# A change to a kernel

A Trainium2 kernel in raw Bass. Each change is traced through the code before it is run; then its result is given, and at the end why.

## The inputs

From the reference program:

~~~python
D_MODEL = 2048
BATCH = 1
SEQ = 512
DEPTH = 1
CHUNK = 64
Q_BLOCK = 128
EPS = 1e-6
ATT_HEADS = 8
ATT_KV_HEADS = 2
HEAD_DIM = 128
ATT_WIDTH = ATT_HEADS * HEAD_DIM
KV_WIDTH = ATT_KV_HEADS * HEAD_DIM
IDX_HEADS = 16
IDX_DIM = 64
INDEX_TOPK = 256
ROPE_THETA = 500000.0
ROPE_FRACTION = 4
SSM_GROUP_CH = 16
SSM_GROUPS = 32
SSM_WIDTH = SSM_GROUPS * SSM_GROUP_CH
SSM_STATE = 64
DT_MIN = 0.001
DT_MAX = 0.1
N_BRANCH = 2
SPLITS = (ATT_WIDTH, KV_WIDTH, KV_WIDTH, ATT_WIDTH,
          IDX_HEADS * IDX_DIM, IDX_DIM, IDX_HEADS,
          SSM_WIDTH, SSM_WIDTH,
          N_BRANCH * D_MODEL)
IN_WIDTH = sum(SPLITS)
kernel_name = "hybrid_dsa_s5_gated_merge"
_drawn_inputs = setup_inputs
def setup_inputs(seed: int = 0) -> dict:
    key = jax.random.key(seed)
    ks = jax.random.split(key, 20)
    f32 = jnp.float32
    def nrm(k, shape, scale):
        return jax.random.normal(k, shape, f32) * scale
    x = jax.random.normal(ks[0], (BATCH, SEQ, D_MODEL), f32)
    offset = jax.random.randint(ks[1], (BATCH, 1), 0, 4096, dtype=jnp.int32)
    positions = offset + jnp.arange(SEQ, dtype=jnp.int32)[None, :]
    g_norm = 1.0 + nrm(ks[2], (DEPTH, D_MODEL), 0.01)
    w_in = nrm(ks[3], (DEPTH, D_MODEL, IN_WIDTH), D_MODEL ** -0.5)
    b_merge = nrm(ks[4], (DEPTH, N_BRANCH * D_MODEL), 0.01)
    a_re = -0.5 + nrm(ks[5], (DEPTH, SSM_GROUPS, SSM_STATE), 0.01)
    a_im = (math.pi * jnp.arange(SSM_STATE, dtype=f32))[None, None, :] + nrm(ks[6], (DEPTH, SSM_GROUPS, SSM_STATE), 0.01)
    log_dt = jax.random.uniform(ks[7], (DEPTH, SSM_GROUPS), f32, math.log(DT_MIN), math.log(DT_MAX))
    ssm_b_re = nrm(ks[8], (DEPTH, SSM_GROUPS, SSM_STATE, SSM_GROUP_CH), (2 * SSM_GROUP_CH) ** -0.5)
    ssm_b_im = nrm(ks[9], (DEPTH, SSM_GROUPS, SSM_STATE, SSM_GROUP_CH), (2 * SSM_GROUP_CH) ** -0.5)
    ssm_c_re = nrm(ks[10], (DEPTH, SSM_GROUPS, SSM_GROUP_CH, SSM_STATE), SSM_STATE ** -0.5)
    ssm_c_im = nrm(ks[11], (DEPTH, SSM_GROUPS, SSM_GROUP_CH, SSM_STATE), SSM_STATE ** -0.5)
    ssm_d = nrm(ks[12], (DEPTH, SSM_GROUPS, SSM_GROUP_CH), 1.0)
    w_glu = nrm(ks[13], (DEPTH, SSM_WIDTH, SSM_WIDTH), SSM_WIDTH ** -0.5)
    b_glu = nrm(ks[14], (DEPTH, SSM_WIDTH), 0.01)
    w_att_out = nrm(ks[15], (DEPTH, ATT_WIDTH, D_MODEL), ATT_WIDTH ** -0.5)
    w_ssm_out = nrm(ks[16], (DEPTH, SSM_WIDTH, D_MODEL), SSM_WIDTH ** -0.5)
    w_out = nrm(ks[17], (DEPTH, D_MODEL, D_MODEL), D_MODEL ** -0.5)
    g_final = 1.0 + nrm(ks[18], (D_MODEL,), 0.01)
    return {"x": x, "positions": positions, "g_norm": g_norm, "w_in": w_in, "b_merge": b_merge,
            "a_re": a_re, "a_im": a_im, "log_dt": log_dt, "ssm_b_re": ssm_b_re, "ssm_b_im": ssm_b_im,
            "ssm_c_re": ssm_c_re, "ssm_c_im": ssm_c_im, "ssm_d": ssm_d, "w_glu": w_glu, "b_glu": b_glu,
            "w_att_out": w_att_out, "w_ssm_out": w_ssm_out, "w_out": w_out, "g_final": g_final}
def setup_inputs(seed=0):
    import zlib
    import numpy as np
    out = dict(_drawn_inputs(seed))
    spreads = {}
    factors = {'g_norm': 8.0,
     'b_merge': 42.529,
     'a_re': 64.0,
     'a_im': 48.168,
     'log_dt': 49.48,
     'ssm_b_re': 64.0,
     'ssm_b_im': 64.0,
     'ssm_c_re': 64.0,
     'ssm_c_im': 64.0,
     'b_glu': 64.0,
     'g_final': 32.297}
    for name, (base, spread) in spreads.items():
        noise = np.random.default_rng([zlib.crc32(name.encode()), seed]).standard_normal(out[name].shape)
        drawn = base * np.exp(spread * noise) if base else spread * noise
        out[name] = __import__('jax').numpy.asarray(drawn.astype(out[name].dtype))
    for name, factor in factors.items():
        out[name] = (out[name] * factor).astype(out[name].dtype)
    return out
~~~

## The kernel

This version passes the check below. Parts that the changes do not touch are left out, as marked.

~~~python
from contextlib import ExitStack
import concourse.bass as bass
import numpy as np
from concourse import mybir
F32 = mybir.dt.float32
F32R = mybir.dt.float32r
I32 = mybir.dt.int32
ALU = mybir.AluOpType
ACT = mybir.ActivationFunctionType
AX_X = mybir.AxisListType.X
P = 128
SEQ = 512
D = 2048
TOK = SEQ // P
KD = D // P
EPS = 1e-6
HEADS, KV_HEADS, HD = 8, 2, 128
ATT_W, KV_W = HEADS * HD, KV_HEADS * HD
IDX_HEADS, IDX_DIM, TOPK, CHUNK = 16, 64, 128, 64
# ... lines 20 to 22 left out
PAIRS = GROUPS // 2
QUADS = PAIRS // 4
WIDTHS = (ATT_W, KV_W, KV_W, ATT_W, IDX_HEADS * IDX_DIM, IDX_DIM, IDX_HEADS, SSM_W, SSM_W, 2 * D)
COL_Q, COL_K, COL_V, COL_AG, COL_QI, COL_KI, COL_WI, COL_U, COL_SG, COL_MERGE = (
    int(c) for c in np.cumsum((0,) + WIDTHS[:-1]))
HALF = D // 2
UNIT = 2048
SLOTS = 3
# ... lines 31 to 35 left out
INV_2PI = float(1.0 / (2.0 * np.pi))
TILES = PAIRS // 2
HALVES = SEQ // 2
# ... lines 39 to 46 stand in the diff
for _name, _n, _k in SEGMENTS:
    UNIT0[_name], TILE0[_name] = _u, _t
    _u, _t = _u + _n, _t + _n * _k
# ... lines 50 to 55 stand in the diff
        m, e = np.frexp(x)
        part = float(np.ldexp(np.round(m * 4096.0), e - 12))
        parts.append(part)
        x = x - part
    return parts
def constants():
    row = np.arange(P)
    freq = np.zeros((P, 4), np.float32)
    for dim, first, rows in ((IDX_DIM, 0, row[0:16]), (IDX_DIM, IDX_DIM, row[64:80]), (HD, 32, row[32:64])):
        half = dim // 8
# ... lines 66 to 72 left out
def hybrid_kernel(nc, x, positions, g_norm, w_in, b_merge, a_re, a_im, log_dt, b_re, b_im, c_re, c_im, d_skip,
# ... lines 74 to 78 left out
    w_out_v = w_out[0].rearrange("(k p) n -> p k n", p=P)
    x_v = x[0].rearrange("(t p) d -> t p d", p=P)
    out_v = out[0].rearrange("(t p) d -> t p d", p=P)
    with ExitStack() as ctx:
        base = -(-nc.sbuf_base // 32) * 32
        cursor = [base]
        def region(size):
            at = cursor[0]
            cursor[0] += size
            return at
        def at(name, offset, shape, dt=F32):
            return nc.alloc_sbuf_tensor_at(name, [P] + shape, dt, offset=offset)
        KB = 1024
        act_hi = at("act_hi", region(32 * KB), [KD, SEQ], F32R)
        act_lo = at("act_lo", region(32 * KB), [KD, SEQ], F32R)
        w_at = region(8 * KB * SLOTS)
# ... lines 95 to 101 stand in the diff
        small = at("small", region(960), [240])
        par = at("par", region(18 * 64), [18, PAIRS])
        rot_at = region(KB)
# ... lines 105 to 107 left out
        r1 = region(32 * KB)
        o = [r1]
        def take(name, shape, dt=F32):
            size = int(np.prod(shape)) * 4
            here = o[0]
# ... lines 113 to 130 left out
        ya = at("ya", r1, [KD, SEQ])
        r2 = region(32 * KB)
# ... lines 133 to 154 left out
        assert o[0] <= r2 + 16 * KB
        gate_s = at("gate_s", r2, [QUADS, SEQ])
        gate_glu = at("gate_glu", r2 + 8 * KB, [QUADS, SEQ])
        yb = at("yb", r2, [KD, SEQ])
# ... lines 159 to 165 stand in the diff
        score = take("score", [P * 9])
        bias0 = take("bias0", [P])
        q_odd_b = at("q_odd_b", o[0], [6, SEQ - P], F32R)
        assert o[0] + 9 * KB <= r3 + 16 * KB
# ... lines 170 to 172 left out
        s_hi = at("s_hi", r3, [QUADS, SEQ], F32R)
        s_lo = at("s_lo", r3 + 8 * KB, [QUADS, SEQ], F32R)
        o[0] = r3
        prod = take("prod", [4, 2 * HALVES])
        x_ri = take("x_ri", [2, 2, HALVES + 1])
# ... lines 178 to 183 stand in the diff
        ang = at("ang", r4, [2, SEQ])
        q_raw = at("q_raw", r4, [2, SEQ])
        assert cursor[0] <= nc.sbuf_usable_end, cursor[0]
        nc.alloc_sbuf_tensor("arena", [P, (cursor[0] - nc.sbuf_base) // 4], F32)
        wide = [ctx.enter_context(nc.psum_tensor(f"banks{2 * i}", [P, 2, 512], F32)) for i in range(4)]
        banks = [wide[i // 2][:, i % 2, :] for i in range(8)]
        stream_bank, pair_bank, turn_bank, sum_bank = banks[0:2], banks[2:4], banks[4:6], banks[6:8]
        def sem(name):
            return ctx.enter_context(nc.semaphore(name))
        raw_loaded = [sem(f"raw_loaded{i}") for i in range(SLOTS)]
        high_done, split_done = sem("high_done"), sem("split_done")
        tile_done, tile_free = sem("tile_done"), sem("tile_free")
        x_loaded = [sem(f"x_loaded{t}") for t in range(TOK)]
        ident_loaded, consts_loaded, rows_loaded, rows_ready, rows_turned, cols_ready = (
            sem(n) for n in ("ident_loaded", "consts_loaded", "rows_loaded", "rows_ready", "rows_turned", "cols_ready"))
# ... lines 199 to 205 left out
        qidx_ready, logit_done, relu_done, acc_done = (sem(n) for n in ("qidx_ready", "logit_done", "relu_done", "acc_done"))
        wv_turned, wv_ready = sem("wv_turned"), sem("wv_ready")
        qk_ready = sem("qk_ready")
        scores_done, masked, exp_done, probs_ready, p_turned, pT_ready, pv_done, att_ready = (
            sem(n) for n in ("scores_done", "masked", "exp_done", "probs_ready", "p_turned", "pT_ready", "pv_done", "att_ready"))
        a_high, a_low = sem("a_high"), sem("a_low")
        par_go, par_done = sem("par_go"), sem("par_done")
        ssm_w_ready, ssm_w_turned, c_w_done = sem("ssm_w_ready"), sem("ssm_w_turned"), sem("c_w_done")
        cb_done, cb_copied, direct_ready, b_w_done = (sem(n) for n in ("cb_done", "cb_copied", "direct_ready", "b_w_done"))
        u_moved, y_moved = ([sem(f"{n}{i}") for i in range(2)] for n in ("u_moved", "y_moved"))
        y_copied = sem("y_copied")
        bu_done, bu_used, x_ready, y_done, gelu_done = (
            sem(n) for n in ("bu_done", "bu_used", "x_ready", "y_done", "gelu_done"))
        gate_ready, gate_used = sem("gate_ready"), sem("gate_used")
# ... lines 220 to 226 stand in the diff
            for name, n, k in reversed(SEGMENTS):
                if u >= UNIT0[name]:
                    return TILE0[name] + (u - UNIT0[name] + 1) * k
            return 0
        def q_parts(h):
            i = h // 2
            return q_even[:, i, :] if h % 2 == 0 else q_odd_a[:, i, :] if i < 2 else q_odd_b[:, i - 2, :]
        def merge1_tile(j):
            return TILE0["merge1_first"] + j if j < EARLY else TILE0["merge1"] + j - EARLY
# ... lines 236 to 242 stand in the diff
        def _(sp):
            def raw(slot, k):
                return w_raw[:, slot, :].rearrange("p (k n) -> p k n", k=k)
            def load(u, k, source):
                if u >= SLOTS:
                    sp.wait_ge(tile_done, tiles_through(u - SLOTS))
                sp.dma_start(raw(u % SLOTS, k), source).then_inc(raw_loaded[u % SLOTS], 16)
            def w_in_cols(col):
                return w_in_v[:, :, col:col + P]
            sp.dma_start(xt[:, 0, :], x_v[0]).then_inc(x_loaded[0], 16)
            sp.dma_start(ident[:, :], c_ident).then_inc(ident_loaded, 16)
            for t in range(1, TOK):
                sp.dma_start(xt[:, t, :], x_v[t]).then_inc(x_loaded[t], 16)
# ... lines 256 to 267 left out
            def turn_u(T):
                i, a = T // 2, T % 2
                if T >= 2:
                    sp.wait_ge(y_done, 4 * T - 4)
                else:
                    sp.wait_ge(tile_done, TILE0["merge0"])
# ... lines 274 to 278 left out
            for n, u in enumerate([*units("merge0"), *units("ssmgate")]):
                load(u, KD, w_in_cols(COL_MERGE + P * n if n < KD else COL_SG + P * (n - KD)))
                if n == 2:
                    turn_u(0)
                    turn_u(1)
                if n >= 6 and n % 2 == 0 and n // 2 <= TILES:
# ... lines 285 to 309 stand in the diff
        def _(pool):
            for table in (rot_idx, rot_head):
                pool.memset(table[:, 0, :], 1.0).then_inc(table_set, 1)
# ... lines 313 to 315 left out
            pool.tensor_copy(row_tile[32:32 + PAIRS, :].rearrange("p (g s) -> p g s", g=2),
                             small[32:32 + PAIRS, LDT_COL:LDT_COL + 2].unsqueeze(2).to_broadcast([PAIRS, 2, STATE])).then_inc(rows_ready, 1)
# ... lines 318 to 321 left out
            pool.tensor_tensor(w_lo[:, 0, 0:n_el], w_raw[:, 0, 0:n_el], w_hi[:, 0, 0:n_el].bitcast(F32), ALU.subtract
                               ).then_inc(early_split, 1)
            pool.wait_ge(raw_loaded[1], 16)
            pool.wait_ge(early_split, 1)
# ... lines 326 to 331 stand in the diff
                n = len(terms)
                for j, (wh, wl, k) in enumerate(terms):
                    nc.tensor.matmul(out_ap, wh, x_hi[k], start=(j == 0), stop=False)
# ... lines 335 to 339 left out
            def wait_split(u):
                if u <= 1:
                    pe.wait_ge(early_split, u + 1)
                else:
                    pe.wait_ge(split_done, u - 1)
            h_hi = [act_hi[:, k, :] for k in range(KD)]
            h_lo = [act_lo[:, k, :] for k in range(KD)]
            def project(name, x_hi, x_lo, k_n):
                per = dict((s, c) for s, _, c in SEGMENTS)[name]
                n_el = per * P
                def body(u, i, between=None):
                    slot = u % SLOTS
                    wait_split(u)
                    for m in range(per):
# ... lines 354 to 359 left out
                        out_ap = stream_bank[parity][:, 0:x_hi[0].shape[-1]]
# ... lines 361 to 496 left out
            def bu_of(T):
# ... lines 498 to 502 left out
                into = [bank[:, :] for bank in (pair_bank, turn_bank)[T % 2]]
# ... lines 504 to 532 left out
            for name, hi, lo, k_n in (("glu", sh, sl, 4), ("merge1_first", h_hi, h_lo, KD), ("ssmout", sh, sl, 4),
                                      ("merge1", h_hi, h_lo, KD)):
                if name == "ssmout":
                    pe.wait_ge(g_ready, 4)
# ... lines 537 to 579 stand in the diff
            def link(ins):
                count[0] += 1
                ins.then_inc(a_step, 1)
                act.wait_ge(a_step, count[0])
            highs = [0]
            def high_through(u_last):
                for u in range(highs[0], min(u_last + 1, LAST_UNIT)):
                    if u == 1:
                        continue
                    n_el = KD * (IDX_DIM + IDX_HEADS) if u == 0 else UNIT
                    act.wait_ge(raw_loaded[u % SLOTS], 16 * (u // SLOTS + 1))
                    nc.scalar.activation(w_hi[:, u % SLOTS, 0:n_el], w_raw[:, u % SLOTS, 0:n_el], ACT.Copy).then_inc(high_done, 1)
                highs[0] = max(highs[0], u_last + 1)
            def copy_tile(t, dst, src, func=ACT.Copy, **kw):
                act.wait_ge(tile_done, t + 1)
                nc.scalar.activation(dst, src, func, **kw).then_inc(tile_free, 1)
# ... lines 596 to 625 left out
            for table, first, to, n_ in ((rot_idx, 0, 0, 32), (rot_idx, IDX_DIM, IDX_DIM, 32), (rot_head, 32, 0, 32)):
                here, there = slice(first, first + n_), slice(to, to + n_)
# ... lines 628 to 635 left out
            nc.scalar.activation(w_idx[:, :, :].rearrange("p t h -> p (t h)"), turn_bank[0][:, 0:TOK * IDX_HEADS], ACT.Copy,
                                 scale=IDX_HEADS ** -0.5).then_inc(wv_ready, 1)
# ... lines 638 to 643 left out
            for dst in [kT[:, i, :] for i in range(2)] + [vT[:, i, :] for i in range(2)] + [qT[:, i, :] for i in range(8)]:
                for item in range(ITEMS_PER_UNIT):
# ... lines 646 to 651 left out
                    nc.scalar.activation(relu[:, n % 2, 0:(b + 1) * P], pair_bank[n % 2][:, 0:(b + 1) * P], ACT.Relu,
                                         scale=IDX_DIM ** -0.5).then_inc(relu_done, 1)
# ... lines 654 to 720 left out
            for i in range(16):
# ... lines 722 to 734 left out
                if i == 10:
                    act.wait_ge(cb_done, 1)
                    act.wait_ge(direct_ready, 1)
                    for jj in range(4):
                        a, b = jj // 2, jj % 2
                        here, there = slice(32 * jj, 32 * jj + 32), slice(64 * b, 64 * b + 32)
# ... lines 741 to 786 left out
            for i in range(4):
                t = TILE0["glu"] + i
                copy_tile(t, gate_glu[:, i, :], stream_bank[t % 2][:, :], ACT.Sigmoid, bias=g_cols[:, 32 + i:33 + i])
# ... lines 790 to 799 stand in the diff
                high_through(UNIT0["merge1_first"] + j + 2)
            for i in range(KD):
                t = TILE0["ssmout"] + i
                copy_tile(t, yb[:, i, :].rearrange("p (k s) -> p s k", s=2), stream_bank[t % 2][:, :].rearrange("p (s k) -> p s k", s=2))
# ... lines 804 to 839 stand in the diff
            count = [0]
            def link(ins):
                count[0] += 1
                ins.then_inc(v_step, 1)
                dve.wait_ge(v_step, count[0])
            lows = [2]
            def low_through(u_last):
                for u in range(lows[0], min(u_last + 1, LAST_UNIT)):
                    dve.wait_ge(high_done, u)
                    v.tensor_tensor(w_lo[:, u % SLOTS, :], w_raw[:, u % SLOTS, :], w_hi[:, u % SLOTS, :].bitcast(F32), ALU.subtract
                                    ).then_inc(split_done, 1)
                lows[0] = max(lows[0], u_last + 1)
# ... lines 852 to 1118 left out
            made = make_e(0)
            low_through(UNIT0["merge0"] + 2)
            for T in range(TILES):
# ... lines 1122 to 1135 left out
                for z_ in (zr, zi):
                    for b in range(2):
                        mag2 = p_(AR)[:, 2 * T + b:2 * T + b + 1].to_broadcast([P, HALVES])
                        part = z_[:, b * HALVES:(b + 1) * HALVES]
# ... lines 1140 to 1156 left out
                if T + 1 < TILES:
                    made = make_e(T + 1)
# ... lines 1159 to 1162 left out
            def split_s(k, ready):
                link(v.tensor_copy(s_hi[:, k, :], uT[:, k, :]))
                v.tensor_tensor(s_lo[:, k, :], uT[:, k, :], s_hi[:, k, :].bitcast(F32), ALU.subtract).then_inc(ready, 1)
# ... lines 1166 to 1170 left out
            for n_, seg, gate_ in ((0, "ssmgate", gate_s), (1, "glu", gate_glu)):
                for k in range(QUADS):
                    dve.wait_ge(tile_free, TILE0[seg] + k + 1)
                    link(v.tensor_tensor(uT[:, k, :], uT[:, k, :], gate_[:, k, :], ALU.mult))
                    if seg == "ssmgate" and k >= 2:
                        low_through(UNIT0["glu"] + k - 2)
            low_through(UNIT0["merge1_first"] + 1)
            for k in range(QUADS):
# ... lines 1179 to 1232 stand in the diff
    from concourse import bacc
    from concourse.bass_utils import run_bass_kernel_spmd
    nc = bacc.Bacc("TRN2", target_bir_lowering=False, num_devices=1)
# ... lines 1236 to 1244 left out
~~~

## The check

Each version is built for the chip and then run in the instruction-level simulator with its race detector on. The run must end, and the outputs must be finite and agree with the reference within bounds. A version can fail by a data race, a semaphore race, a deadlock, NaN or inf, wrong values, a read of memory that it has not written, or a refusal by the build. The simulator fills memory that was never written with NaN and refuses most reads of bytes that still belong to an earlier tile.

## Change 1, to the kernel above

~~~diff
--- before.py
+++ after.py
@@ -39,8 +39,11 @@
 BASE = 16
 SEGMENTS = [("kidx", 1, 1), ("qidx", 8, 1), ("k", 2, 1), ("v", 2, 1), ("q", 8, 1), ("attgate", 8, 1), ("u", 4, 1),
             ("attout", 8, 2), ("merge0", 16, 1), ("ssmgate", 4, 1), ("glu", 1, 4), ("merge1_first", 2, 1),
-            ("ssmout", 4, 4), ("merge1", 14, 1), ("out", 16, 1)]
+            ("ssmout", 4, 4), ("merge1", 14, 1), ("out", 0, 1)]
 EARLY = 2
+HALF_K = KD // 2
+MERGE_ORDER = [0, 1, HALF_K, HALF_K + 1] + [k + HALF_K * i for k in range(2, HALF_K) for i in range(2)]
+RING = 4 * SLOTS
 PER_UNIT = {name: k for name, _, k in SEGMENTS}
 UNIT0, TILE0 = {}, {}
 _u = _t = 0
@@ -50,6 +53,15 @@
 ITEMS_PER_UNIT = 4
 ATT_STEPS = {("attgate", 6): range(0, 5), ("attgate", 7): range(5, 10),
              ("u", 0): range(10, 18), ("u", 1): range(18, 27), ("u", 2): range(27, 35)}
+def block_at(n):
+    half, second, k = n // (2 * HALF_K), n // HALF_K % 2, n % HALF_K
+    return half, second, k
+def quarter_at(n):
+    half, second, k = block_at(n)
+    return half * 7 * HALF_K + (3 * HALF_K + 4 * k if second else 3 * k)
+def turned_at(n):
+    half, second, k = block_at(n)
+    return half * 5 * HALF_K + (2 * HALF_K + 3 * k if second else 2 * k)
 def split12(x):
     parts = []
     for _ in range(3):
@@ -95,7 +107,9 @@
         w_raw = at("w_raw", w_at, [SLOTS, UNIT])
         w_lo = at("w_lo", w_at, [SLOTS, UNIT], F32R)
         w_hi = at("w_hi", region(8 * KB * SLOTS), [SLOTS, UNIT], F32R)
-        uT = at("uT", region(8 * KB), [QUADS, SEQ])
+        uT_at = region(8 * KB)
+        uT = at("uT", uT_at, [QUADS, SEQ])
+        g_last = at("g_last", uT_at, [D])
         ident = at("ident", region(KB // 2), [P])
         cols = at("cols", region(32), [4])
         g_cols = at("g_cols", region(160), [40])
@@ -159,7 +173,8 @@
         res = at("res", r2, [TOK, D])
         fin = at("fin", r1, [2, HALF])
         square_out = at("square_out", r1 + 8 * KB, [2, SEQ])
-        g_last = at("g_last", r1 + 16 * KB, [D])
+        ya_r = at("ya_r", r1, [KD, SEQ], F32R)
+        u2, u4 = at("u2", uT_at, [2, SEQ]), at("u4", uT_at + 4 * KB, [2, SEQ])
         r3 = region(16 * KB)
         square = at("square", r3 + 8 * KB, [D])
         o[0] = r3
@@ -178,6 +193,7 @@
         assert o[0] <= r3 + 16 * KB
         r4 = region(4 * KB)
         gate = at("gate", r4, [2, SEQ])
+        kept1 = at("kept1", r4, [2, SEQ])
         b_raw = at("b_raw", r4, [2, PAIRS, GCH])
         b_bar = at("b_bar", r4 + 2 * KB, [2, PAIRS, GCH])
         spare = at("spare", r4, [PAIRS, 2 * GCH])
@@ -220,7 +236,12 @@
         s_ready, g_ready, m_high, m_low = sem("s_ready"), sem("g_ready"), sem("m_high"), sem("m_low")
         bank_taken, squares_done, final_done, stored = (sem(n) for n in ("bank_taken", "squares_done", "final_done", "stored"))
         scale_ready, final_rest_done, first_squared, first_scaled = (sem(n) for n in ("scale_ready", "final_rest_done", "first_squared", "first_scaled"))
-        res_loaded, gf_loaded, bank_done = sem("res_loaded"), sem("gf_loaded"), sem("bank_done")
+        gf_loaded = sem("gf_loaded")
+        res_loaded = [sem(f"res_loaded{half}") for half in range(2)]
+        q_loaded = [sem(f"q_loaded{i}") for i in range(RING)]
+        sums_made, t_made, q_high, q_split, q_done = (sem(n) for n in ("sums_made", "t_made", "q_high", "q_split", "q_done"))
+        p1_saved, u2_made, u4_made, shared_added, part_ready = (
+            sem(n) for n in ("p1_saved", "u2_made", "u4_made", "shared_added", "part_ready"))
         kidx_raw, nmax_ready, bc_loaded = (sem(n) for n in ("kidx_raw", "nmax_ready", "bc_loaded"))
         block = ctx.enter_context(nc.Block())
         def tiles_through(u):
@@ -236,7 +257,19 @@
         def units(name):
             n = dict((s, c) for s, c, _ in SEGMENTS)[name]
             return range(UNIT0[name], UNIT0[name] + n)
-        LAST_UNIT = UNIT0["out"] + 16
+        LAST_UNIT = UNIT0["out"]
+        BLOCKS = 4 * HALF_K
+        LAST_ORDER = (3, 0, 1, 2)
+        SPLIT_ORDER = [(0, k) for k in range(5)] + [(0, 5), (1, 0), (1, 1), (0, 6), (1, 2), (1, 3), (0, 7), (1, 4), (1, 5), (1, 6), (1, 7)]
+        SPLIT_AT = {2: SPLIT_ORDER[5:8], 3: SPLIT_ORDER[8:11], 4: SPLIT_ORDER[11:14], 5: SPLIT_ORDER[14:16]}
+        LAST_TOKENS = (2, 0, 3, 1)
+        a_banks, b_banks, c_banks, d_banks = banks[0:2], banks[2:4], banks[4:6], banks[6:8]
+        def done_at(n, i, tb):
+            return 2 * (quarter_at(n) + i) + tb + 1
+        def ring(g):
+            return (LAST_UNIT + g // 4) % SLOTS, slice(g % 4 * 512, g % 4 * 512 + 512)
+        def sums12(k):
+            return (s_hi[:, k, :], s_lo[:, k, :]) if k < QUADS else (act_hi[:, k - QUADS, :], act_hi[:, k, :])
         N_ROWS = 108
         G_COL, LDT_COL, D_COL = 192, 208, 212
         @block.sync
@@ -285,25 +318,39 @@
                     turn_u(n // 2 - 1)
             load(UNIT0["glu"], 4, w_glu_v)
             for i, u in enumerate(units("merge1_first")):
-                load(u, KD, w_in_cols(COL_MERGE + D + P * i))
+                load(u, KD, w_in_cols(COL_MERGE + D + P * MERGE_ORDER[i]))
             for i, u in enumerate(units("ssmout")):
                 load(u, 4, w_ssm_v[:, :, SSM_W * i:SSM_W * (i + 1)])
             for i, u in enumerate(units("merge1")):
-                load(u, KD, w_in_cols(COL_MERGE + D + EARLY * P + P * i))
-            for half in range(2):
-                for c in range(8):
-                    load(UNIT0["out"] + 8 * half + c, 2, w_out_v[:, 2 * c:2 * c + 2, half * 1024:half * 1024 + 1024])
-                if half == 0:
-                    sp.wait_ge(gate_used, 2 * KD)
-                    for t in range(TOK):
-                        sp.dma_start(res[:, t, :], x_v[t]).then_inc(res_loaded, 16)
-                    sp.wait_ge(m_low, KD)
-                    sp.dma_start(g_last[:, :], g_final.rearrange("(a d) -> a d", a=1).to_broadcast([P, D])
-                                 ).then_inc(gf_loaded, 16)
-            for t in range(TOK):
-                sp.wait_ge(final_done, t + 1)
+                load(u, KD, w_in_cols(COL_MERGE + D + P * MERGE_ORDER[EARLY + i]))
+            def load_quarter(g, k, col):
+                if g < RING:
+                    sp.wait_ge(tile_done, tiles_through(LAST_UNIT - SLOTS + g // 4))
+                else:
+                    sp.wait_ge(q_done, 2 * (g - RING + 1))
+                slot, part = ring(g)
+                sp.dma_start(w_raw[:, slot, part], w_out_v[:, k, col:col + 512]).then_inc(q_loaded[g % RING], 16)
+            def load_res(half, ts):
+                for t in ts:
+                    sp.dma_start(res[:, t, half * HALF:(half + 1) * HALF], x_v[t][:, half * HALF:(half + 1) * HALF]
+                                 ).then_inc(res_loaded[half], 16)
+            for n in range(BLOCKS):
+                half, second, k = block_at(n)
+                b11, b12, b21, b22 = ((k + HALF_K * i, half * HALF + 512 * j) for i in range(2) for j in range(2))
+                for i, (kk, col) in enumerate((b11, b21, b22, b12) if second else (b11, b12, b22)):
+                    load_quarter(quarter_at(n) + i, kk, col)
+                if n == 7:
+                    sp.wait_ge(m_low, 2 * HALF_K)
+                    load_res(0, range(TOK))
+                if n == 10:
+                    load_res(1, range(TOK))
+                if n == BLOCKS - 3:
+                    sp.wait_ge(shared_added, 16)
+                    sp.dma_start(g_last[:, :], g_final.rearrange("(a d) -> a d", a=1).to_broadcast([P, D])).then_inc(gf_loaded, 16)
+            for i, t in enumerate(LAST_TOKENS):
+                sp.wait_ge(final_done, i + 1)
                 sp.dma_start(out_v[t][:, 0:HALF], res[:, t, 0:HALF]).then_inc(stored, 16)
-                sp.wait_ge(final_rest_done, t + 1)
+                sp.wait_ge(final_rest_done, i + 1)
                 sp.dma_start(out_v[t][:, HALF:D], res[:, t, HALF:D]).then_inc(stored, 16)
             sp.wait_ge(stored, 2 * 16 * TOK)
         @block.gpsimd
@@ -326,6 +373,17 @@
             pool.tensor_scalar(w_hi[:, 1, :], w_raw[:, 1, :], 1.0, 1.0, ALU.mult, ALU.mult).then_inc(early_high, 1)
             pool.wait_ge(early_high, 1)
             pool.tensor_tensor(w_lo[:, 1, :], w_raw[:, 1, :], w_hi[:, 1, :].bitcast(F32), ALU.subtract).then_inc(early_split, 1)
+            for half in range(2):
+                pool.wait_ge(res_loaded[half], 16 * TOK)
+                if half:
+                    pool.wait_ge(bank_taken, 8)
+                col = half * HALF
+                for ready, sources, into in ((p1_saved, kept1, ((0, 0),)), (u2_made, u2, ((2, 0),)), (u4_made, u4, ((0, 512), (2, 512)))):
+                    for tb in range(2):
+                        pool.wait_ge(ready, 2 * half + tb + 1)
+                        for t, c in into:
+                            part = res[:, t + tb, col + c:col + c + 512]
+                            pool.tensor_tensor(part, part, sources[:, tb, :], ALU.add).then_inc(shared_added, 1)
         @block.tensor
         def _(pe):
             def product(out_ap, terms, x_hi, x_lo, between):
@@ -537,43 +595,47 @@
                 unit = project(name, hi, lo, k_n)
                 for i, u in enumerate(units(name)):
                     unit(u, i)
-            def out_bank(half, t, n, ks):
-                for k in ks:
-                    if half == 0 and (k, t, n) == (0, 0, 0):
-                        pe.wait_ge(tile_free, TILE0["out"])
-                    if half == 1 and k == 0:
-                        pe.wait_ge(bank_taken, 2 * t + n + 1)
-                    slot = (UNIT0["out"] + 8 * half + k // 2) % SLOTS
-                    out_ap = banks[2 * t + n][:, :]
-                    m_hi, m_lo = (s_hi, s_lo) if k < QUADS else (act_hi, act_lo)
-                    mh, ml = m_hi[:, k, t * P:(t + 1) * P], m_lo[:, k, t * P:(t + 1) * P]
-                    w = slice(k % 2 * 1024 + n * 512, k % 2 * 1024 + n * 512 + 512)
-                    nc.tensor.matmul(out_ap, mh, w_hi[:, slot, w], start=(k == 0), stop=False)
-                    nc.tensor.matmul(out_ap, mh, w_lo[:, slot, w], start=False, stop=False)
-                    last = nc.tensor.matmul(out_ap, ml, w_hi[:, slot, w], start=False, stop=(k == KD - 1))
-                return last
-            for half in range(2):
-                for c in range(7 - half):
-                    wait_split(UNIT0["out"] + 8 * half + c)
-                    if half == 0:
-                        pe.wait_ge(m_low, 2 * c + 2)
-                    for k in (2 * c, 2 * c + 1):
-                        for t in (1, 2, 3, 0):
-                            for n in range(2):
-                                last = out_bank(half, t, n, (k,))
-                    last.then_inc(tile_done, 1)
+            def block_product(bank, g, m_hi, m_lo, start, stop):
+                slot, part = ring(g)
+                nc.tensor.matmul(bank[:, :], m_hi, w_hi[:, slot, part], start=start, stop=False)
+                nc.tensor.matmul(bank[:, :], m_hi, w_lo[:, slot, part], start=False, stop=False)
+                return nc.tensor.matmul(bank[:, :], m_lo, w_hi[:, slot, part], start=False, stop=stop)
+            def first_pass(n, i, tb):
+                half, _, k = block_at(n)
+                hi, lo = sums12(k)
+                this, that = slice(tb * P, tb * P + P), slice((2 + tb) * P, (2 + tb) * P + P)
+                bank, m_hi, m_lo = ((a_banks, ya_r[:, k, that], ya_r[:, k, this]), (c_banks, hi[:, this], lo[:, this]),
+                                    (b_banks, hi[:, that], lo[:, that]))[i]
+                if half == 1 and k == 0:
+                    pe.wait_ge(bank_taken, (4, 6, 8)[i])
+                return block_product(bank[tb], quarter_at(n) + i, m_hi, m_lo, k == 0, k == HALF_K - 1)
+            def second_pass(n, i, tb):
+                half, _, k = block_at(n)
+                this, that = slice(tb * P, tb * P + P), slice((2 + tb) * P, (2 + tb) * P + P)
+                row = HALF_K + k
+                bank, m_hi, m_lo = ((d_banks, act_hi[:, row, that], ya_r[:, row, that]), (a_banks, act_hi[:, row, this], ya_r[:, row, this]),
+                                    (c_banks, act_lo[:, k, that], act_lo[:, row, that]), (b_banks, act_lo[:, k, this], act_lo[:, row, this]))[i]
+                if k == 0:
+                    if i == 0 and half == 1:
+                        pe.wait_ge(bank_taken, 2)
+                    if i >= 1:
+                        pe.wait_ge((p1_saved, u4_made, u2_made)[i - 1], 2 * half + 2)
+                return block_product(bank[tb], quarter_at(n) + i, m_hi, m_lo, k == 0, k == HALF_K - 1)
+            for n in range(BLOCKS - 2):
+                half, second, k = block_at(n)
+                if n == 0:
+                    pe.wait_ge(tile_free, TILE0["out"])
                 if half == 0:
-                    wait_split(UNIT0["out"] + 7)
-                    pe.wait_ge(m_low, KD)
-                    for t in range(TOK):
-                        for n in range(2):
-                            last = out_bank(half, t, n, (14, 15))
-                            last.then_inc(bank_done if (t, n) != (TOK - 1, 1) else tile_done, 1)
-                else:
-                    wait_split(LAST_UNIT - 1)
-                    for t in range(TOK):
-                        for n in range(2):
-                            out_bank(half, t, n, range(12, KD)).then_inc(bank_done, 1)
+                    pe.wait_ge(m_low, SPLIT_ORDER.index((second, k)) + 1)
+                for i in range(4 if second else 3):
+                    pe.wait_ge(q_split, quarter_at(n) + i + 1)
+                    for tb in range(2):
+                        (second_pass if second else first_pass)(n, i, tb).then_inc(q_done, 1)
+            for tb in range(2):
+                for n in (BLOCKS - 2, BLOCKS - 1):
+                    pe.wait_ge(q_split, quarter_at(n) + 4)
+                    for i in LAST_ORDER:
+                        second_pass(n, i, tb).then_inc(q_done, 1)
         @block.scalar
         def _(act):
             count = [0]
@@ -790,10 +852,27 @@
             def merge1_gate(j):
                 act.wait_ge(gate_used, KD + j - 1)
                 t = merge1_tile(j)
-                copy_tile(t, gate[:, j % 2, :], stream_bank[t % 2][:, :], ACT.Sigmoid, bias=g_cols[:, 16 + j:17 + j])
-            def high_of_merge(k):
-                act.wait_ge(gate_used, KD + k + 1)
-                nc.scalar.activation((s_hi if k < QUADS else act_hi)[:, k, :], ya[:, k, :], ACT.Copy).then_inc(m_high, 1)
+                copy_tile(t, gate[:, j % 2, :], stream_bank[t % 2][:, :], ACT.Sigmoid,
+                          bias=g_cols[:, 16 + MERGE_ORDER[j]:17 + MERGE_ORDER[j]])
+            def high_of_first(k):
+                act.wait_ge(sums_made, 2 * k + 2)
+                nc.scalar.activation(ya_r[:, k, HALVES:SEQ], ya[:, k, 0:HALVES], ACT.Copy)
+                nc.scalar.activation(sums12(k)[0], yb[:, k, :], ACT.Copy).then_inc(m_high, 1)
+            def high_of_second(k):
+                row = HALF_K + k
+                nc.scalar.activation(act_hi[:, row, :], ya[:, row, :], ACT.Copy)
+                nc.scalar.activation(act_lo[:, k, :], yb[:, row, :], ACT.Copy).then_inc(m_high, 1)
+            def high_of_quarters(n):
+                second = block_at(n)[1]
+                for i in range(4 if second else 3):
+                    g = quarter_at(n) + i
+                    slot, part = ring(g)
+                    made = ((3, 0, 0, 1) if second else (0, 1, 2))[i]
+                    if made:
+                        act.wait_ge(t_made, turned_at(n) + made)
+                    else:
+                        act.wait_ge(q_loaded[g % RING], 16 * (g // RING + 1))
+                    nc.scalar.activation(w_hi[:, slot, part], w_raw[:, slot, part], ACT.Copy).then_inc(q_high, 1)
             high_through(UNIT0["glu"] + 2)
             for j in range(EARLY):
                 merge1_gate(j)
@@ -804,36 +883,55 @@
                 if i % 4 == 2:
                     high_through(UNIT0["ssmout"] + i // 4 + 2)
             for j in range(EARLY, KD):
+                if j == KD - 1:
+                    high_of_quarters(0)
+                    high_of_quarters(1)
                 merge1_gate(j)
                 high_through(UNIT0["merge1"] + j - EARLY + 2)
-                if 8 <= j < 8 + QUADS:
-                    high_of_merge(j - 8)
-            act.wait_ge(tile_done, TILE0["out"])
-            for k in range(QUADS, KD):
-                high_of_merge(k)
-            high_through(UNIT0["out"] + 9)
-            act.wait_ge(first_scaled, TOK)
-            for t in range(TOK):
-                for c in range(2):
-                    act.wait_ge(bank_taken, 2 * t + c + 1)
-                    if t or c:
-                        act.wait_ge(first_squared, 2 * t + c)
-                    nc.scalar.activation(square_out[:, 0, :], res[:, t, c * 512:c * 512 + 512], ACT.Square,
-                                         accum_out=small[:, 160 + 4 * t + c:161 + 4 * t + c]).then_inc(first_squared, 1)
+                if j in (5, 7, 9, 11):
+                    high_of_first((j - 5) // 2)
+            high_of_first(4)
+            def scale_half(i):
+                t = LAST_TOKENS[i]
+                act.wait_ge(scale_ready, i + 1)
+                nc.scalar.activation(res[:, t, HALF:D], fin[:, i % 2, :], ACT.Copy, scale=small[:, 188 + t:189 + t]
+                                     ).then_inc(final_rest_done, 1)
+            def square_of(t, n, col):
+                return nc.scalar.activation(square_out[:, 0, :], res[:, t, n * 512:n * 512 + 512], ACT.Square, accum_out=small[:, col:col + 1])
+            for n in range(2, BLOCKS):
+                half, second, k = block_at(n)
+                high_of_quarters(n)
+                for which, kk in SPLIT_AT.get(n, ()):
+                    (high_of_first, high_of_second)[which](kk)
+                if second and k == 1:
+                    if half:
+                        act.wait_ge(shared_added, 8)
+                    for tb in range(2):
+                        act.wait_ge(q_done, done_at(n - 2, 0, tb))
+                        nc.scalar.activation(kept1[:, tb, :], a_banks[tb][:, :], ACT.Copy).then_inc(p1_saved, 1)
+                if half and second and 2 <= k <= 5:
+                    if k == 2:
+                        act.wait_ge(first_scaled, TOK)
+                        act.wait_ge(bank_taken, 8)
+                    t = k - 2
+                    for c in range(2):
+                        if t or c:
+                            act.wait_ge(first_squared, 2 * t + c)
+                        square_of(t, c, 160 + 4 * t + c).then_inc(first_squared, 1)
             act.wait_ge(first_squared, 2 * TOK)
-            high_through(LAST_UNIT - 1)
-            for t in range(TOK):
-                act.wait_ge(bank_taken, 8 + 2 * t + 1)
-                link(nc.scalar.activation(square_out[:, 0, :], res[:, t, HALF:HALF + 512], ACT.Square, accum_out=small[:, 162 + 4 * t:163 + 4 * t]))
+            for i, t in enumerate(LAST_TOKENS):
+                order = (3, 2) if t >= 2 else (2, 3)
+                act.wait_ge(part_ready, 2 * i + 1)
+                link(square_of(t, order[0], 162 + 4 * t))
                 link(nc.scalar.activation(square_out[:, 1, 0:4], small[:, 160 + 4 * t:164 + 4 * t], ACT.Copy, scale=1.0 / D,
                                           accum_out=small[:, 180 + t:181 + t]))
-                act.wait_ge(bank_taken, 8 + 2 * t + 2)
-                link(nc.scalar.activation(square_out[:, 0, :], res[:, t, HALF + 512:D], ACT.Square, accum_out=small[:, 176 + t:177 + t]))
+                act.wait_ge(part_ready, 2 * i + 2)
+                link(square_of(t, order[1], 176 + t))
                 nc.scalar.activation(small[:, 184 + t:185 + t], small[:, 176 + t:177 + t], ACT.Sqrt, bias=small[:, 180 + t:181 + t],
                                      scale=1.0 / D).then_inc(squares_done, 1)
-                act.wait_ge(scale_ready, t + 1)
-                nc.scalar.activation(res[:, t, HALF:D], fin[:, t % 2, :], ACT.Copy, scale=small[:, 188 + t:189 + t]
-                                     ).then_inc(final_rest_done, 1)
+                if i:
+                    scale_half(i - 1)
+            scale_half(TOK - 1)
         @block.vector
         def _(dve):
             v = nc.vector
@@ -1179,54 +1277,161 @@
                 split_s(k, g_ready)
             low_through(UNIT0["ssmout"] + 1)
             dve.wait_ge(gate_used, KD)
-            def low_of_merge(k):
-                m_hi, m_lo = (s_hi, s_lo) if k < QUADS else (act_hi, act_lo)
-                dve.wait_ge(m_high, k + 1)
-                v.tensor_tensor(m_lo[:, k, :], ya[:, k, :], m_hi[:, k, :].bitcast(F32), ALU.subtract).then_inc(m_low, 1)
-            for j in range(KD):
-                dve.wait_ge(tile_free, TILE0["ssmout"] + j + 1 if j < EARLY else merge1_tile(j) + 1)
-                g_ = gate[:, j % 2, :]
-                link(v.tensor_tensor(g_, g_, yb[:, j, :], ALU.mult))
-                v.tensor_tensor(ya[:, j, :], ya[:, j, :], g_, ALU.add).then_inc(gate_used, 1)
-                if 9 <= j < 9 + QUADS:
-                    low_of_merge(j - 9)
-                low_through(UNIT0["merge1"] + 1 if j == EARLY - 1 else UNIT0["merge1"] + j - EARLY + 2 if j >= EARLY else 0)
-            for k in range(QUADS, KD):
-                low_of_merge(k)
-            def add_bank(half, t, n):
-                part = res[:, t, half * HALF + n * 512:half * HALF + n * 512 + 512]
-                v.tensor_tensor(part, banks[2 * t + n][:, :], part, ALU.add).then_inc(bank_taken, 1)
-            low_through(UNIT0["out"] + 7)
+            def sums_of(k):
+                a11, a21, a12, a22 = (ya[:, k + HALF_K * j, HALVES * i:HALVES * i + HALVES] for j in range(2) for i in range(2))
+                s1, s2, s3, s4 = (yb[:, k + HALF_K * j, HALVES * i:HALVES * i + HALVES] for j in range(2) for i in range(2))
+                v.tensor_tensor(s3, a11, a21, ALU.subtract)
+                link(v.tensor_tensor(s1, a21, a22, ALU.add))
+                v.tensor_tensor(s2, s1, a11, ALU.subtract).then_inc(sums_made, 1)
+                dve.wait_ge(sums_made, 2 * k + 1)
+                v.tensor_tensor(s4, a12, s2, ALU.subtract).then_inc(sums_made, 1)
+            def low_of_first(k):
+                hi, lo = sums12(k)
+                dve.wait_ge(m_high, SPLIT_ORDER.index((0, k)) + 1)
+                v.tensor_tensor(ya_r[:, k, 0:HALVES], ya[:, k, 0:HALVES], ya_r[:, k, HALVES:SEQ].bitcast(F32), ALU.subtract)
+                v.tensor_tensor(lo, yb[:, k, :], hi.bitcast(F32), ALU.subtract).then_inc(m_low, 1)
+            def low_of_second(k):
+                row = HALF_K + k
+                dve.wait_ge(sums_made, 2 * k + 2)
+                dve.wait_ge(m_high, SPLIT_ORDER.index((1, k)) + 1)
+                v.tensor_tensor(ya_r[:, row, :], ya[:, row, :], act_hi[:, row, :].bitcast(F32), ALU.subtract)
+                v.tensor_tensor(act_lo[:, row, :], yb[:, row, :], act_lo[:, k, :].bitcast(F32), ALU.subtract).then_inc(m_low, 1)
+            def turned(n):
+                second = block_at(n)[1]
+                g, t0 = quarter_at(n), turned_at(n)
+                w = [w_raw[:, ring(g + i)[0], ring(g + i)[1]] for i in range(4 if second else 3)]
+                def loaded(i):
+                    dve.wait_ge(q_loaded[(g + i) % RING], 16 * ((g + i) // RING + 1))
+                if second:
+                    b11, b21, b22, b12 = w
+                    loaded(2)
+                    loaded(3)
+                    v.tensor_tensor(b12, b22, b12, ALU.subtract).then_inc(t_made, 1)
+                    loaded(0)
+                    dve.wait_ge(t_made, t0 + 1)
+                    v.tensor_tensor(b11, b11, b12, ALU.add).then_inc(t_made, 1)
+                    loaded(1)
+                    dve.wait_ge(t_made, t0 + 2)
+                    v.tensor_tensor(b11, b21, b11, ALU.subtract).then_inc(t_made, 1)
+                else:
+                    b11, b12, b22 = w
+                    loaded(0)
+                    loaded(1)
+                    v.tensor_tensor(b12, b12, b11, ALU.subtract).then_inc(t_made, 1)
+                    loaded(2)
+                    dve.wait_ge(t_made, t0 + 1)
+                    v.tensor_tensor(b22, b22, b12, ALU.subtract).then_inc(t_made, 1)
+            def low_of_quarters(n):
+                for i in range(4 if block_at(n)[1] else 3):
+                    g = quarter_at(n) + i
+                    slot, part = ring(g)
+                    dve.wait_ge(q_high, g + 1)
+                    v.tensor_tensor(w_lo[:, slot, part], w_raw[:, slot, part], w_hi[:, slot, part].bitcast(F32), ALU.subtract
+                                    ).then_inc(q_split, 1)
             for t in range(TOK):
                 v.memset(small[:, 163 + 4 * t:164 + 4 * t], EPS * D).then_inc(first_scaled, 1)
-            dve.wait_ge(res_loaded, 16 * TOK)
-            dve.wait_ge(gf_loaded, 16)
-            low_through(UNIT0["out"] + 9)
-            for t in range(TOK):
-                for n in range(2):
-                    if (t, n) == (TOK - 1, 1):
-                        dve.wait_ge(tile_done, TILE0["out"] + 8)
-                    else:
-                        dve.wait_ge(bank_done, 2 * t + n + 1)
-                    add_bank(0, t, n)
-            dve.wait_ge(first_squared, 2 * TOK)
-            for t in range(TOK):
-                v.tensor_tensor(res[:, t, 0:HALF], res[:, t, 0:HALF], g_last[:, 0:HALF], ALU.mult).then_inc(first_scaled, 1)
-            low_through(LAST_UNIT - 1)
-            for t in range(TOK):
-                if t >= 2:
-                    dve.wait_ge(final_rest_done, t - 1)
-                for n in range(2):
-                    dve.wait_ge(bank_done, 7 + 2 * t + n + 1)
-                    add_bank(1, t, n)
-                    dve.wait_ge(bank_taken, 8 + 2 * t + n + 1)
-                    here = slice(HALF + n * 512, HALF + n * 512 + 512)
-                    link(v.tensor_tensor(fin[:, t % 2, n * 512:n * 512 + 512], res[:, t, here], g_last[:, here], ALU.mult))
-                dve.wait_ge(squares_done, t + 1)
+            for j in range(KD):
+                k = MERGE_ORDER[j]
+                if j == KD - 1:
+                    for n in range(2):
+                        turned(n)
+                        low_of_quarters(n)
+                dve.wait_ge(tile_free, TILE0["ssmout"] + k + 1 if j < EARLY else merge1_tile(j) + 1)
+                g_ = gate[:, j % 2, :]
+                link(v.tensor_tensor(g_, g_, yb[:, k, :], ALU.mult))
+                v.tensor_tensor(ya[:, k, :], ya[:, k, :], g_, ALU.add).then_inc(gate_used, 1)
+                if j == EARLY or j % 2 == 1 and j > EARLY:
+                    dve.wait_ge(gate_used, KD + j + 1)
+                    sums_of(j // 2 - (j == EARLY))
+                if j in (6, 8, 10, 12):
+                    low_of_first((j - 6) // 2)
+                low_through(UNIT0["merge1"] + 1 if j == EARLY - 1 else UNIT0["merge1"] + j - EARLY + 2 if j >= EARLY else 0)
+            low_of_first(4)
+            turned(2)
+            def add_part(t, col, bank):
+                part = res[:, t, col:col + 512]
+                return v.tensor_tensor(part, bank[:, :], part, ALU.add)
+            def mix(half):
+                n = 2 * HALF_K * half + HALF_K - 1
+                if half:
+                    dve.wait_ge(shared_added, 8)
+                for tb in range(2):
+                    dve.wait_ge(q_done, done_at(n, 2, tb))
+                    dve.wait_ge(p1_saved, 2 * half + tb + 1)
+                    v.tensor_tensor(u2[:, tb, :], b_banks[tb][:, :], kept1[:, tb, :], ALU.add).then_inc(u2_made, 1)
+                for tb in range(2):
+                    dve.wait_ge(u2_made, 2 * half + tb + 1)
+                    v.tensor_tensor(u4[:, tb, :], c_banks[tb][:, :], u2[:, tb, :], ALU.add).then_inc(u4_made, 1)
+            def take_first_half():
+                n = 2 * HALF_K - 1
+                dve.wait_ge(shared_added, 8)
+                for i, t0, col, bank in ((0, 2, 0, d_banks), (1, 0, 0, a_banks), (2, 0, 512, c_banks)):
+                    for tb in range(2):
+                        dve.wait_ge(q_done, done_at(n, i, tb))
+                        add_part(t0 + tb, col, bank[tb]).then_inc(bank_taken, 1)
+                for tb in range(2):
+                    dve.wait_ge(q_done, done_at(n, 3, tb))
+                    add_part(2 + tb, 512, b_banks[tb])
+                    dve.wait_ge(bank_taken, tb + 1)
+                    add_part(2 + tb, 0, b_banks[tb]).then_inc(bank_taken, 1)
+            for n in range(2, BLOCKS):
+                half, second, k = block_at(n)
+                low_of_quarters(n)
+                for which, kk in SPLIT_AT.get(n, ()):
+                    (low_of_first, low_of_second)[which](kk)
+                if second and k == 1:
+                    mix(half)
+                if n == 2 * HALF_K + 1:
+                    take_first_half()
+                if n >= BLOCKS - 2:
+                    dve.wait_ge(gf_loaded, 16)
+                    dve.wait_ge(first_squared, 2 * TOK)
+                    for t in (2 * (n - BLOCKS + 2), 2 * (n - BLOCKS + 2) + 1):
+                        v.tensor_tensor(res[:, t, 0:HALF], res[:, t, 0:HALF], g_last[:, 0:HALF], ALU.mult).then_inc(first_scaled, 1)
+                if n + 1 < BLOCKS:
+                    turned(n + 1)
+            def last_bank(tb, i):
+                dve.wait_ge(q_done, 2 * quarter_at(BLOCKS - 2) + 8 * tb + 4 + LAST_ORDER.index(i) + 1)
+                return (d_banks, a_banks, c_banks, b_banks)[i][tb]
+            def multiplied(i, t, col):
+                here = slice(col, col + 512)
+                link(v.tensor_tensor(fin[:, i % 2, col - HALF:col - HALF + 512], res[:, t, here], g_last[:, here], ALU.mult))
+            def late_tokens(tb):
+                t, i = 2 + tb, 2 * tb
+                if tb:
+                    dve.wait_ge(final_rest_done, i - 1)
+                bank = last_bank(tb, 3)
+                add_part(t, HALF + 512, bank).then_inc(part_ready, 1)
+                link(add_part(t, HALF, bank))
+                dve.wait_ge(part_ready, 2 * i + 1)
+                multiplied(i, t, HALF + 512)
+                add_part(t, HALF, last_bank(tb, 0)).then_inc(part_ready, 1)
+                dve.wait_ge(part_ready, 2 * i + 2)
+                multiplied(i, t, HALF)
+            def early_tokens(tb):
+                t, i = tb, 2 * tb + 1
+                if tb:
+                    dve.wait_ge(final_rest_done, i - 1)
+                for c, b in ((0, 1), (1, 2)):
+                    add_part(t, HALF + 512 * c, last_bank(tb, b)).then_inc(part_ready, 1)
+                    dve.wait_ge(part_ready, 2 * i + c + 1)
+                    multiplied(i, t, HALF + 512 * c)
+            def finish(i):
+                t = LAST_TOKENS[i]
+                dve.wait_ge(squares_done, i + 1)
                 v.reciprocal(small[:, 188 + t:189 + t], small[:, 184 + t:185 + t]).then_inc(scale_ready, 1)
-                dve.wait_ge(scale_ready, t + 1)
+                dve.wait_ge(scale_ready, i + 1)
                 dve.wait_ge(first_scaled, 2 * TOK)
                 v.tensor_scalar(res[:, t, 0:HALF], res[:, t, 0:HALF], small[:, 188 + t:189 + t], None, ALU.mult).then_inc(final_done, 1)
+            dve.wait_ge(shared_added, 16)
+            late_tokens(0)
+            early_tokens(0)
+            finish(0)
+            late_tokens(1)
+            finish(1)
+            early_tokens(1)
+            finish(2)
+            finish(3)
 _INS = ["x", "positions", "g_norm", "w_in", "b_merge", "a_re", "a_im", "log_dt", "ssm_b_re", "ssm_b_im", "ssm_c_re",
         "ssm_c_im", "ssm_d", "w_glu", "b_glu", "w_att_out", "w_ssm_out", "w_out", "g_final"]
 def kernel(**inputs):
~~~

### Trace

1. The hunks, in order.
- Constants: the "out" segment goes to 0 units. `HALF_K` = 8, `RING` = 12, and `MERGE_ORDER` = 0,1,8,9,2,10,3,11,...,7,15. `quarter_at` and `turned_at` are new.
- Memory: `g_last` moves onto `uT`, and the new `u2` and `u4` are placed there. `ya_r` is an F32R tensor placed on the bytes of `ya`. `kept1` lies on `gate`.
- Semaphores: `res_loaded` per half, twelve `q_loaded`, and the q_*, t_made, sums_made, u2/u4 and part_ready counters.
- SP: 512-column quarter loads, two res loads, a later `g_last` load, and stores in `LAST_TOKENS` order.
- Pool: adds `kept1`, `u2` and `u4` into `res`.
- PE: seven block products on four bank pairs.
- ACT: splits, quarter highs, `kept1`, squares.
- DVE: sums, lows, `turned`, `mix`, and the tail.

2. Algebra. `sums_of` gives s1=a21+a22, s2=s1-a11, s3=a11-a21, s4=a12-s2. First-type blocks turn b12 into t1=b12-b11 and b22 into t2=b22-t1. Second-type blocks turn b12 into t3=b22-b12 and b11 into b21-(b11+t3), which is -t4. The products are p1 in a, p5=s1·t1 in c, p6=s2·t2 in b, then -p4 in d, p2 in a, p3=s4·b22 in c and p7=s3·t3 in b. `mix` makes u2=p1+p6 and u4=u2+p5. The outputs are c11=p1+p2, c12=u4+p3, c21=u2+p7-p4 and c22=u4+p7. Pool puts `kept1` on tokens 0-1 col 0, `u2` on tokens 2-3 col 0, and `u4` on col 512 of both. `take_first_half` adds d, a, c, and b twice, at the matching places. The signs and places agree.

3. Operand halves. `ya_r[:, k, HALVES:SEQ]` receives the high of a11 over a21. Is a21 still needed? Only s1 and s3 read it, and `act.wait_ge(sums_made, 2 * k + 2)` follows both. `first_pass` takes the high from `that` and the low from `this`, as written. For k≥4, `sums12` uses `act_hi[0..3]` for highs and `act_hi[4..7]` for lows; the second type uses `act_hi[8..15]`, `act_lo[k]` and `act_lo[8+k]`. These are disjoint. `high_of_first(4)` comes after `merge1_gate(15)`, whose `tile_done` wait covers the last reader of the old `act_hi`.

4. Merge order. At j=2 k=8 is merged and `sums_of(0)` runs; j=3 runs sums 1, j=5 sums 2 (k=2,10), j=15 sums 7. `dve.wait_ge(gate_used, KD + j + 1)` holds the reads until the `ya` write has landed. ACT takes high 0 at j=5, and DVE low 0 at j=6 with m_high≥1. `SPLIT_ORDER` has 16 entries; the slices 5:8, 8:11, 11:14 and 14:16 on both engines cover the rest. Loads and `g_cols` both use `MERGE_ORDER`.

5. The early quarters at j=15. g=0..3 wait for unit LAST-3, and g=4,5 for LAST-2, the j=14 tile. Can PE finish that tile while ACT and DVE sit in quarters? Its split was issued by j=13 on both engines, and its bank was freed by the j=12 copy. It can.

6. Ring. `w_raw` and `w_lo` share `w_at`, so a low destroys the raw quarter. Does `turned` need a destroyed one? `turned(n)` precedes `low_of_quarters(n)`, and other blocks use other quarters. The low waits `q_high`, so ACT has read. Reload g waits `2 * (g - RING + 1)`, which is both tb products of g-12. g=12 needs 2, and g=111 needs 200, met after block 28 (quarters 96-99), before the reordered last two blocks. ACT's `made` = (3,0,0,1) and (0,1,2) match the `t_made` order, and each of these values implies that the quarter's load landed.

7. Semaphore counts. `quarter_at`: n=7→21, 8→24, 15→52, 16→56, 31→108. `turned_at`: 8→16, 16→40. These match 3/4 quarters and 2/3 turns per block. The waits on `q_loaded` are 16 per lap, and the next lap is gated by `q_done`, so no later load can fill an earlier wait.

8. Deadlock at block 8. PE i=1 waits `p1_saved` 2, which ACT gives in n=9 after `high_of_quarters(9)`. Load 31 needs q_done 40, quarter 19, in block 6. DVE reaches `mix` before `turned(10)`. In half 1, load 87 needs 152, quarter 75 in block 22; `p1_saved` 4 follows. At block 16 PE waits `bank_taken` 4, 6 and 8; DVE gives them at n=17, whose load 61 needs only 100. At n=7 SP waits m_low 16, reached at DVE n=5 on quarters already requested. At n=29 it waits `shared_added` 16, which needs only `mix(1)` at n=25.

9. PSUM. Does any copy meet PE in one bank? ACT reads a after `done_at(n-2,0,tb)`, and PE re-enters a after `p1_saved`. DVE reads b and c after `done_at(n,2,tb)`, which by MATMUL program order covers i=1; re-entry waits `u2_made` and `u4_made`. In half 1, a, c, b wait 4, 6, 8 and d waits 2, matching the order d,a,c,b. Each group owns a whole 2 KiB bank, so no start clears another group's bits.

10. Reused SBUF. `res` over `yb`: SP waits `m_low` 16, after all `yb` reads. `kept1` over `gate`: ACT has passed sums_made 16, after the last gate read. In half 1 ACT waits `shared_added` 8, and DVE does so for `u2`/`u4`; the u4 adds are 4 of each 8, so both halves total 16. `g_last` waits for 16. `square_out` covers `ya_r` rows 4 and 5; PE's last use is in block 23's pass or earlier, and ACT waited for q_done 156 at n=25. `fin` covers rows 0-3, written only in the tail, while PE reads rows 14 and 15. The Pool operands are all SBUF fp32, and no Pool add reads another's output.

11. Half-0 tail. The squares wait `bank_taken` 8, and the DVE scaling waits `first_squared` 8 and `gf_loaded`. In `take_first_half` the double add on tokens 2-3 waits `bank_taken` tb+1. The EPS memsets move before the merge; any earlier users of those `small` columns would be in lines left out, so nothing is claimed of them.

12. Last blocks. PE runs tb=0 for blocks 30 and 31, then tb=1, order 3,0,1,2. `last_bank` waits 208+8·tb+4+index+1, which matches. Token order is 2,0,3,1. `part_ready` is 1,2 for token 2, 3,4 for token 0, 5,6 for token 3, 7,8 for token 1. ACT squares chunk 3 first for late tokens, matching the first finished part. `late_tokens(1)` waits `final_rest_done` 1: `scale_half(0)` needs `finish(0)`, already issued. `early_tokens(1)` waits 2, which needs `finish(1)`, issued before it. No cycle is left.

13. Accuracy and limits. High/low splits are made after the fp32 sums, and the extra additions cost a few rounding units. Total semaphores and possible name clashes sit in lines left out. The riskiest access is the quarter reload over `w_raw`/`w_lo`, closed by `sp.wait_ge(q_done, 2 * (g - RING + 1))`. No fault was found in the printed lines, so the forecast is a pass.

Verdict before the run: it passes the check (chance of passing: 84 in 100).

### Result

The version passed the check. It also gave the right result on a Trainium2 chip.

## Why change 1 passed

A near version deadlocked:

~~~text
DeadlockException: Deadlock detected!
simulate(): machine quiescent with 27 timeline(s) still parked — deadlock:
  core 0 I-10256: parked on SemWait { wait: SyncWait { sync_type: semaphore, id: 96, ant_name: Some("barrier_Pool_Activation_PE_DVE_SP_gather"), wait_mode: sem_ge_imm, wait_value: Some(4), wait_reg: None }, receive_overhead_ns: 8 }
  core 0 I-310: parked on SemWait { wait: SyncWait { sync_type: semaphore, id: 105, ant_name: Some("tile_done"), wait_mode: sem_ge_imm, wait_value: Some(87), wait_reg: None }, receive_overhead_ns: 0 }
[cut]
~~~

From that version to this one (the hunks that bear on the fault; 16 others are left out):

~~~diff
--- before.py
+++ after.py
@@ -43,5 +43,5 @@
 EARLY = 2
 HALF_K = KD // 2
-MERGE_ORDER = [k + HALF_K * i for k in range(HALF_K) for i in range(2)]
+MERGE_ORDER = [0, 1, HALF_K, HALF_K + 1] + [k + HALF_K * i for k in range(2, HALF_K) for i in range(2)]
 RING = 4 * SLOTS
 PER_UNIT = {name: k for name, _, k in SEGMENTS}
@@ -1343,7 +1341,7 @@
                 link(v.tensor_tensor(g_, g_, yb[:, k, :], ALU.mult))
                 v.tensor_tensor(ya[:, k, :], ya[:, k, :], g_, ALU.add).then_inc(gate_used, 1)
-                if j % 2 == 1:
+                if j == EARLY or j % 2 == 1 and j > EARLY:
                     dve.wait_ge(gate_used, KD + j + 1)
-                    sums_of(j // 2)
+                    sums_of(j // 2 - (j == EARLY))
                 if j in (6, 8, 10, 12):
                     low_of_first((j - 6) // 2)
~~~

The easiest place to break is the start of the merge, where DVE both consumes ssmout tiles and makes the splits that PE needs for later ones.

Before the merge DVE has run only `low_through(UNIT0["ssmout"] + 1)`. The next lows come from `low_through(UNIT0["merge1"] + 1 if j == EARLY - 1 ...)`, after the j=1 merge, whose wait is `TILE0["ssmout"] + k + 1`. With `TILE0["ssmout"]` = 75, `MERGE_ORDER = [0, 1, HALF_K, HALF_K + 1] + ...` makes that wait 77, a tile of ssmout unit 0, already split.

The near version's order began 0, 8. At j=1 DVE waited `tile_free` 84, a tile of ssmout unit 2. PE's `wait_split` for that unit needed a low that DVE issues only after this wait, which is a cycle.

`tile_done` then stops at 83. SP's load for the second merge1 unit waits `tiles_through` of ssmout unit 2, which is 87, the value in the message. That I-310 is this load is likely, since the message names no engine. The rule is the code's own wait cycle. `if j == EARLY or j % 2 == 1 and j > EARLY` moves `sums_of` to match the new order.

The trace in hindsight. No step decided it: step 4 recited `MERGE_ORDER` and the later sums but never tested the j=1 wait on `tile_free` against the lows issued before it, and the deadlock checks began at step 5 with j=15. Steps 8, 9 and 12 closed real risks in the block loop, PSUM and the tail, and their numbers recount. One false step: step 8, `shared_added` 16 "needs only `mix(1)`"; Pool also waits `res_loaded[1]` 64, which that call does not imply, though those loads are issued at n=10, so no cycle follows. Step 11 left the early EPS memsets open because the other users of `small` are not printed; the pass settles that for the simulator, and the chip run gave the right result.

To carry over. When a loop's processing order is permuted, recompute each wait indexed by the permuted value and check that the same engine does not issue, only after that wait, the work the awaited tile needs.
